# A change to a kernel

A Trainium2 kernel in Tile. Each change is traced through the code before it is run; then its result is given, and at the end why.

## The inputs

From the reference program:

~~~python
D_MODEL = 1024
BATCH = 1
SEQ = 512
DEPTH = 1
RMS_EPS = 1e-6
NEG_INF = -1e30
S5_WIDTH = D_MODEL // 2
S5_GROUP = 16
S5_GROUPS = S5_WIDTH // S5_GROUP
S5_STATE = 64
N_Q_HEADS = 16
N_KV_HEADS = 4
HEAD_DIM = 64
Q_PER_KV = N_Q_HEADS // N_KV_HEADS
WINDOW = 128
ATTN_BLOCK = 128
N_BUCKETS = 32
MAX_DISTANCE = 128
PEER_HEADS = 8
PEER_KEY_DIM = 128
N_SUB_KEYS = 128
N_EXPERTS = N_SUB_KEYS * N_SUB_KEYS
PEER_TOPK = 16
PEER_TOKEN_BLOCK = 128
Q_WIDTH = N_Q_HEADS * HEAD_DIM
KV_WIDTH = N_KV_HEADS * HEAD_DIM
GATE_WIDTH = 2 * D_MODEL
IN_WIDTH = S5_WIDTH + Q_WIDTH + 2 * KV_WIDTH + GATE_WIDTH
DEPTH_2 = 2
A_HEADS = 4
A_QK_DIM = 64
A_V_DIM = 2 * A_QK_DIM
B_Q_HEADS = 8
B_KV_HEADS = 2
B_HEAD_DIM = 64
BAND_BLOCK = 128
C_HEADS = 4
C_Q_RANK = 384
C_KV_RANK = 256
C_NOPE_DIM = 128
C_ROPE_DIM = 64
C_V_DIM = 128
ROPE_THETA = 10000.0
Q_BLOCK = 128
MIX_WIDTH = 512
N_BRANCH = 3
D_FF = 2816
EPS = 1e-6
NEG_INF_2 = -1e30
A_QK_COLS = A_HEADS * 2 * A_QK_DIM
def setup_inputs(seed=0):
    out = dict(first_inputs(seed))
    for name, value in second_inputs(seed + 1).items():
        if name != "x":
            out[name + "_2"] = value
    return out
def setup_inputs(seed=0):
    import zlib
    import numpy as np
    out = dict(_drawn_inputs(seed))
    spreads = {}
    factors = {'ln1_g': 7.16,
     'b_gate': 8.0,
     's5_lambda_re': 8.0,
     's5_log_step': 2.674,
     's5_b_re': 3.605,
     's5_b_im': 3.636,
     's5_c_re': 3.603,
     's5_c_im': 3.57,
     'q_norm_g': 8.0,
     'k_norm_g': 8.0,
     'rel_bias_table': 5.329,
     'attn_sinks': 8.0,
     'ln2_g': 8.0,
     'peer_w_query': 2.982,
     'peer_sub_keys': 2.987,
     'peer_u': 3.305,
     'peer_v': 2.954,
     'b_gate_2': 8.0,
     'b_sinks_2': 25.291,
     'c_q_norm_2': 8.0,
     'c_kv_norm_2': 8.0,
     'a_subln_2': 4.993,
     'ffn2_norm_2': 4.389}
    for name, (base, spread) in spreads.items():
        noise = np.random.default_rng([zlib.crc32(name.encode()), seed]).standard_normal(out[name].shape)
        drawn = base * np.exp(spread * noise) if base else spread * noise
        out[name] = __import__('jax').numpy.asarray(drawn.astype(out[name].dtype))
    for name, factor in factors.items():
        out[name] = (out[name] * factor).astype(out[name].dtype)
    return out
~~~

## The kernel

This version passes the check below. Parts that the changes do not touch are left out, as marked.

~~~python
import math
from contextlib import ExitStack
import numpy as np
import concourse.bass as bass
import concourse.tile as tile
from concourse import mybir
from concourse.masks import make_identity
F32 = mybir.dt.float32
F32R = mybir.dt.float32r
U32 = mybir.dt.uint32
AF = mybir.ActivationFunctionType
ALU = mybir.AluOpType
AX = mybir.AxisListType
PSUM = bass.MemoryType.PSUM
DRAM = bass.MemoryType.DRAM
P = 128
D = 1024
S = 512
ND = D // P
NT = S // P
EPS = 1e-6
FT = 22
NEG = -1e30
MAGIC = 12582912.0
def bc(ap, shape):
    return ap.to_broadcast(shape)
class Mat:
    def __init__(self, k, ap, on_pool=None, pool=None, bufs=None):
        if isinstance(on_pool, int):
            n = on_pool
            on_pool = lambda c: c % n != 0
        self.k, self.ap, self.cur, self.on_pool = k, ap, {}, on_pool or (lambda c: False)
        self.pool, (self.wr, self.wh) = pool or k.stream, bufs or (k.WR, k.WH)
    def unit(self, u):
        c = u // 8
        if c not in self.cur:
            k, nc = self.k, self.k.nc
            if len(self.cur) > 1:
                self.cur.pop(min(self.cur))
            n = k.uid()
            raw = self.pool.tile([P, 1024], F32, tag="wr", bufs=self.wr, name=f"wr{n}")
            nc.sync.dma_start(raw, self.ap[c])
            hi = self.pool.tile([P, 1024], F32R, tag="wh", bufs=self.wh, name=f"wh{n}")
            nc.scalar.copy(hi, raw)
            lo = self.pool.tile([P, 1024], F32R, tag="wl", bufs=self.wh, name=f"wl{n}")
            eng = nc.gpsimd if self.on_pool(c) else nc.vector
            eng.tensor_tensor(lo, raw, hi.bitcast(F32), op=ALU.subtract)
            self.cur[c] = (hi, lo)
        hi, lo = self.cur[c]
        j = u % 8
        return hi[:, j * P:(j + 1) * P], lo[:, j * P:(j + 1) * P]
class Kern:
    WR = 3
    WH = 2
    def __init__(self, ctx, tc, A, cols):
        self.ctx, self.tc, self.nc, self.A = ctx, tc, tc.nc, A
        self.n = 0
        nc = self.nc
        self.const = ctx.enter_context(tc.tile_pool(name="const", bufs=1, reuse_waits="tile"))
        self.stream = ctx.enter_context(tc.tile_pool(name="stream", bufs=2))
        self.ps = ctx.enter_context(tc.tile_pool(name="ps", bufs=2, space=PSUM))
        self.xT = self.const.tile([P, ND, S], F32, name="xT")
        self.ident = self.const.tile([P, P], F32, name="ident")
        make_identity(nc, self.ident)
        self.ones = self.const.tile([P, P], F32, name="ones")
# ... lines 66 to 75 left out
    def col(self, name, i=0, n=1):
        o = self.off[name] + i
        return self.colt[:, o:o + n]
    def bank(self, tag, bufs):
        return self.ps.tile([P, S], F32, tag=tag, bufs=bufs, name=f"{tag}{self.uid()}")
# ... lines 81 to 84 left out
    def tr(self):
        return self.bank("tr", 2)
    def pv(self):
        return self.bank("pv", 1)
    def t(self, pool, shape, tag, bufs=None, dt=F32):
        return pool.tile(shape, dt, tag=tag, bufs=bufs, name=f"{tag}_{self.uid()}")
# ... lines 91 to 93 left out
        nc.vector.tensor_tensor(lo, src, hi.bitcast(F32), op=ALU.subtract)
    def split_g(self, hi, lo, src, g):
        nc = self.nc
        nc.scalar.activation(hi, src, AF.Copy, scale=g)
        nc.vector.scalar_tensor_tensor(lo, src, g, hi.bitcast(F32), op0=ALU.mult, op1=ALU.subtract)
    def proj(self, w, u0, xs, ps=None, first=True, last=True):
        nc = self.nc
        if ps is None:
            ps = self.mm()
        n = len(xs)
        for k, (xh, xl) in enumerate(xs):
            wh, wl = w.unit(u0 + k)
            nc.tensor.matmul(ps, wh, xh, start=(first and k == 0), stop=False)
            nc.tensor.matmul(ps, wh, xl, start=False, stop=False)
            nc.tensor.matmul(ps, wl, xh, start=False, stop=(last and k == n - 1))
        return ps
    def rstd(self, pool, ss, n, dim, tag, bufs=2):
        nc = self.nc
        v = self.t(pool, [P, n], tag + "v", 2)
        nc.vector.tensor_scalar(v, ss, 1.0 / dim, EPS, op0=ALU.mult, op1=ALU.add)
        r = self.t(pool, [P, n], tag, bufs)
        nc.gpsimd.tensor_tensor(r, v, bc(self.mhalf, [P, n]), op=ALU.pow)
        return r
    def col_to_row(self, rcol, dst=None):
        nc = self.nc
        ps = self.tr()
        for tt in range(NT):
            nc.tensor.transpose(ps[:, tt * P:(tt + 1) * P], bc(rcol[:, tt:tt + 1], [P, P]), self.ident)
# ... lines 122 to 153 stand in the diff
        for tt in range(NT):
            nc.tensor.transpose(ps[:, tt * P:(tt + 1) * P], src[:, tt * P:(tt + 1) * P], self.ident)
        v = self.t(pool, [P, NT, P], tag, bufs)
        nc.scalar.copy(v, ps.rearrange("p (a b) -> p a b", a=NT))
        return v
    def stack_q(self, pool, src, g=None, tag="qs", bufs=4):
        nc = self.nc
        out = []
        for b in range(2):
            a, o = slice(64 * b, 64 * b + 64), slice(64 - 64 * b, 128 - 64 * b)
            q = self.t(pool, [P, S], tag, bufs, F32R)
            if g is None:
                nc.scalar.copy(q[a], src[a])
                nc.vector.tensor_tensor(q[o], src[a], q[a].bitcast(F32), op=ALU.subtract)
            else:
                nc.scalar.activation(q[a], src[a], AF.Copy, scale=g[a])
                nc.vector.scalar_tensor_tensor(q[o], src[a], g[a], q[a].bitcast(F32), op0=ALU.mult,
                                               op1=ALU.subtract)
            out.append(q)
        return out
    def stack_k1(self, pool, src, b, tag="ks", bufs=4):
# ... lines 175 to 179 left out
        nc.scalar.copy(kh[a], src[a])
        nc.scalar.copy(kh[o], src[a])
# ... lines 182 to 192 stand in the diff
                pa = self.proj(w13, 16 * f, xs)
                a = self.t(pool, [P, S], "a", 2)
                nc.vector.tensor_tensor(a, pa, rbc, op=ALU.mult)
                nc.scalar.activation(a, a, AF.Silu)
                pg = self.proj(w13, 16 * f + 8, xs)
                g = self.t(pool, [P, S], "g", 2)
                nc.vector.tensor_tensor(g, pg, rbc, op=ALU.mult)
# ... lines 200 to 208 stand in the diff
        T = self.t(pool, [P, S], tag, bufs)
        nc.vector.tensor_tensor(T, pz, rbc, op=ALU.mult)
        nc.scalar.activation(T, T, AF.Tanh, bias=bcol, scale=0.5)
        return T
    def half_cols(self, pool, name, n):
# ... lines 214 to 230 stand in the diff
        self.dist = pool.tile([P, W], F32, name="dist")
        nc.gpsimd.iota(self.dist, pattern=[[1, W]], base=-384, channel_multiplier=-1,
# ... lines 233 to 241 stand in the diff
        self.nc.vector.tensor_tensor_reduce(out=e, in0=ps, in1=bias, scale=1.0, scalar=-3.0e38, op0=ALU.add,
                                            op1=ALU.max, accum_out=m)
    def transpose_rows(self, p, nb, pt, c0):
        nc = self.nc
        ps = self.tr()
# ... lines 247 to 249 left out
    def pv_mm(self, ps, v, kbs, pt, cols=slice(0, P)):
        nc = self.nc
# ... lines 252 to 258 stand in the diff
            for d in range(ND):
# ... lines 260 to 289 stand in the diff
        for i in range(2):
            nc.vector.tensor_tensor(pr[:64, i:i + 1], self.col(f"a_lambda_{l}", 2 * i)[:64],
                                    self.col(f"a_lambda_{l}", 2 * i + 1)[:64], op=ALU.mult)
        pl = self.tr()
        nc.tensor.matmul(pl[:, :2], self.ones[:64], pr[:64], start=True, stop=True)
# ... lines 295 to 301 left out
        nc.vector.tensor_tensor(nlam, ee[:, 1:2], ee[:, 0:1], op=ALU.subtract)
        nc.vector.tensor_scalar(nlam, nlam, -lam_init, None, op0=ALU.add)
        gs = self.t(pool, [P, 1], "gs", 1)
        nc.vector.tensor_scalar(gs, self.col(f"a_subln_{l}"), 1.0 - lam_init, None, op0=ALU.mult)
        for h in range(4):
            slope = 2.0 ** (-8.0 * (h + 1) / 4)
            bias = self.t(pool, [P, 896], "bias", 2)
            nc.scalar.mul(bias, self.dist, -8.0 * slope)
            q = self.stack_q(pool, proj_in(3 * h))
            kf = proj_in(3 * h + 1)
            k = [self.stack_k1(pool, kf, b) for b in range(2)]
            v = self.to_tokens(pool, proj_in(3 * h + 2), "vt", 2)
            po = self.pv()
            for qp in range(2):
                pt = self.t(pool, [P, NT, 2 * P], "pt", 2)
                for qi in range(2):
# ... lines 318 to 321 left out
                    for i in range(2):
# ... lines 323 to 328 left out
                        es.append(e)
# ... lines 330 to 334 left out
                    nc.vector.tensor_tensor(c[:, 1:2], c[:, 1:2], nlam, op=ALU.mult)
# ... lines 336 to 341 stand in the diff
            ss = self.sumsq(pool, [o], "e", 6)
            r = self.rstd(pool, ss, NT, P, "ro")
# ... lines 344 to 350 stand in the diff
        v = self.to_tokens(pool, proj_in(13), "vt", 2)
        nsink = self.t(pool, [P, 8], "nsink", 1)
        nc.vector.tensor_scalar(nsink, self.col(f"b_sinks_{l}", 0, 8), -1.0, None, op0=ALU.mult)
        for hp in range(4):
            kh = hp // 2
            q = self.stack_q(pool, proj_in(14 + hp))
            bias = self.t(pool, [P, 2, 384], "bias", 2)
            for j in range(2):
                nc.scalar.mul(bias[:, j], self.distb, -8.0 * 2.0 ** (-8.0 * (2 * hp + j + 1) / 8))
            hs = slice(2 * hp, 2 * hp + 2)
            for n in range(NT):
                lo, hi = max(n - 1, 0), min(n + 1, NT - 1)
                nb = hi - lo + 1
                K = nb * P
                d0 = (lo - n + 1) * P
                pt = self.t(pool, [P, NT, 2 * P], "pt", 2)
# ... lines 367 to 370 left out
                for j in range(2):
# ... lines 372 to 377 left out
                    es.append(e)
# ... lines 379 to 385 left out
                nc.vector.reciprocal(c, c)
# ... lines 387 to 398 stand in the diff
        def latent(m0, n, gname, tag):
            hi = self.t(pool, [P, n, S], tag + "h", 1, F32R)
            lo = self.t(pool, [P, n, S], tag + "l", 1, F32R)
            fs = []
            for i in range(n):
                f = proj_in(m0 + i)
                self.split_g(hi[:, i], lo[:, i], f, self.col(gname, i))
                fs.append(f)
            r = self.rstd(pool, self.sumsq(pool, fs, "e", 6), NT, n * P, "r" + tag)
            rb = self.t(pool, [P, S], "rb" + tag, 1)
            self.col_to_row(r, rb)
            return [(hi[:, i], lo[:, i]) for i in range(n)], rb
        cq, rq = latent(18, 3, f"c_q_norm_{l}", "cq")
        ckv, rkv = latent(21, 2, f"c_kv_norm_{l}", "ckv")
        ps = self.proj(w_in, 8 * 23, xs)
        csk = self.t(pool, [P, S], "csr", 1)
        nc.vector.tensor_tensor(csk, self.cs, rbc, op=ALU.mult)
# ... lines 416 to 423 left out
        def part(w, u, xx, r):
            ps = self.proj(w, u, xx)
            f = self.t(pool, [P, S], "tf", 3)
            nc.vector.tensor_tensor(f, ps, r, op=ALU.mult)
            return f
        def two(f, tag):
            a = self.t(pool, [P, S], tag, 4, F32R)
            b = self.t(pool, [P, S], tag, 4, F32R)
            self.split(a, b, f)
            return a, b
        for h in range(4):
            qn = two(part(w_uq, 6 * h, cq, rq), "qs")
            qp = two(part(w_uq, 6 * h + 3, cq, csq), "qs")
            kn = two(part(w_ukv, 4 * h, ckv, rkv), "ks")
            v = self.to_tokens(pool, part(w_ukv, 4 * h + 2, ckv, rkv), "vt", 2)
            po = self.pv()
            for q2 in range(2):
                pt = self.t(pool, [P, NT, 2 * P], "pt", 2)
                for qi in range(2):
# ... lines 443 to 446 left out
                    for i, (a, b) in enumerate(pairs):
# ... lines 448 to 451 left out
                    nc.vector.tensor_reduce(m, ps, axis=AX.X, op=ALU.max)
                    nc.vector.tensor_scalar(m, m, -scale, None, op0=ALU.mult)
                    nc.scalar.activation(e, ps, AF.Exp, bias=m, scale=scale, accum_out=c)
# ... lines 455 to 471 stand in the diff
    def s5_params(self, pool):
        nc = self.nc
        N = 16
        def small(tag, n=N):
            return self.t(pool, [P, n], tag, 1)
        tt = nc.vector.tensor_tensor
        two = small("two")
        nc.vector.memset(two, 2.0)
        lr, li, ls = self.col("s5_lambda_re", 0, N), self.col("s5_lambda_im", 0, N), self.col("s5_log_step", 0, N)
        L = math.log2(math.e)
        Lh = math.floor(L * 2048) / 2048
        xh = self.t(pool, [P, N], "lsh", 1, F32R)
        xl = self.t(pool, [P, N], "lsl", 1, F32R)
        self.split(xh, xl, ls)
        y1, y2, p1, step = small("y1"), small("y2"), small("p1"), small("step")
        nc.vector.tensor_scalar(y1, xh.bitcast(F32), Lh, None, op0=ALU.mult)
        nc.vector.tensor_scalar(y2, xh.bitcast(F32), L - Lh, None, op0=ALU.mult)
        nc.vector.scalar_tensor_tensor(y2, xl.bitcast(F32), L, y2, op0=ALU.mult, op1=ALU.add)
        nc.gpsimd.tensor_tensor(p1, two, y1, op=ALU.pow)
        nc.gpsimd.tensor_tensor(step, two, y2, op=ALU.pow)
        tt(step, step, p1, op=ALU.mult)
        mag = small("mag")
        tt(mag, lr, step, op=ALU.mult)
# ... lines 495 to 497 left out
        tt(phi, li, step, op=ALU.mult)
# ... lines 499 to 514 left out
        tt(cn, cn, cn, op=ALU.mult)
# ... lines 516 to 521 left out
        tt(den, lr, lr, op=ALU.mult)
        tt(u, li, li, op=ALU.mult)
        tt(den, den, u, op=ALU.add)
        nc.vector.reciprocal(den, den)
        cr, ci = small("cr"), small("ci")
        tt(u, ar, lr, op=ALU.mult)
        tt(v, ai, li, op=ALU.mult)
        tt(cr, u, v, op=ALU.add)
        tt(u, ai, lr, op=ALU.mult)
        tt(v, ar, li, op=ALU.mult)
        tt(ci, u, v, op=ALU.subtract)
        tt(cr, cr, den, op=ALU.mult)
        tt(ci, ci, den, op=ALU.mult)
        br = self.t(pool, [P, N, 16], "s5br", 1)
# ... lines 536 to 542 left out
        tt(bbr, br, crb, op=ALU.mult)
        tt(tmp, bi, cib, op=ALU.mult)
        tt(bbr, bbr, tmp, op=ALU.subtract)
        tt(bbi, bi, crb, op=ALU.mult)
        tt(tmp, br, cib, op=ALU.mult)
        tt(bbi, bbi, tmp, op=ALU.add)
# ... lines 549 to 559 left out
    def s5_quarter(self, pool, a, par, u, y):
        nc = self.nc
        mag, sn, cn, src, ex = par
        tt = nc.vector.tensor_tensor
# ... lines 564 to 577 left out
        co = self.t(pool, [P, 4, S], "cos", 1)
        si = self.t(pool, [P, 4, S], "sin", 1)
# ... lines 580 to 604 left out
        py = self.pv()
        for q in range(4):
            C, Z = co[:, q], si[:, q]
# ... lines 608 to 622 left out
            hr, hi, t3, t4 = (self.t(pool, [P, S], n, 2) for n in ("hr", "hi", "t1", "t2"))
# ... lines 624 to 635 left out
    def bias_scratch(self, pool, dpool):
        nc = self.nc
        tab = self.t(pool, [32, 16], "rtab", 1)
        oh = self.t(pool, [32, P], "roh", 1)
        nc.sync.dma_start(tab, self.A["rel_bias_table"])
        nc.sync.dma_start(oh, self.A["t5_onehot"])
        ps = self.tr()
# ... lines 643 to 651 left out
    def first(self):
        tc, nc, A = self.tc, self.nc, self.A
        with tc.tile_pool(name="b1", bufs=1, reuse_waits="tile") as pool, tc.tile_pool(name="b1d", bufs=1, space=DRAM) as dpool:
            w_in = Mat(self, A["w_in"], 2)
            T1 = self.xT
            T2 = self.t(pool, [P, ND, S], "T2", 1)
            qr = self.t(pool, [P, ND, S], "qr", 1)
# ... lines 659 to 669 stand in the diff
                for i in range(4):
                    lin(i, u[:, i])
                par = self.s5_params(pa)
# ... lines 673 to 679 left out
                def gates(n):
                    nonlocal m
                    for _ in range(n):
# ... lines 683 to 688 left out
                        else:
                            i = m - 16
                            T = (T1 if i < 8 else T2)[:, i % 8]
                            nc.vector.tensor_tensor(T, self.proj(w_in, 8 * m, xs), rbc, op=ALU.mult)
                            nc.scalar.activation(T, T, AF.Tanh, bias=hb[:, i:i + 1], scale=0.5)
                        m += 1
                        if 4 < m <= 12 and m % 2 == 0:
                            rq.append(self.head_ss(pool, [qr[:, m - 6], qr[:, m - 5]], "rq", 4))
                        if m == 14:
                            rk.append(self.head_ss(pool, [kr[:, 0], kr[:, 1]], "rk", 1))
                for a in range(4):
                    self.s5_quarter(pa, a, par, u[:, a], u[:, a])
                    gates(7)
            mix = T1
            with tc.tile_pool(name="b1b", bufs=1, reuse_waits="tile") as pb:
# ... lines 704 to 715 stand in the diff
        ys = [(yh[:, i], yl[:, i]) for i in range(4)]
        for i in range(4):
            pb = self.proj(w, 8 * i, ys)
            b = self.t(pool, [P, S], "gb", 2)
            nc.scalar.activation(b, pb, AF.Tanh, scale=0.5)
            pa = self.proj(w, 8 * i + 4, ys)
            nc.vector.scalar_tensor_tensor(b, b, 1.0, pa, op0=ALU.add, op1=ALU.mult)
# ... lines 723 to 725 left out
        for m in range(ND):
            ps = self.proj(wb, 4 * m, gs)
            nc.vector.scalar_tensor_tensor(mix[:, m], mix[:, m], 1.0, ps, op0=ALU.add, op1=ALU.mult)
    def head_ss(self, pool, tiles, tag, bufs):
        nc = self.nc
        n = len(tiles)
# ... lines 732 to 738 stand in the diff
                                 start=True, stop=True)
        r = self.rstd(pool, ps[:, :NT * 2 * n], NT * 2 * n, 64, tag, bufs)
        return r.rearrange("p (t h) -> p t h", t=NT)
    def attention1(self, pool, qr, kr, vr, rep, rq, rk):
        tc, nc, A = self.tc, self.nc, self.A
        gq = self.t(pool, [P, 1], "gq", 1)
        nc.vector.tensor_scalar(gq, self.col("q_norm_g"), 0.125, None, op0=ALU.mult)
        nsink = self.t(pool, [P, 16], "nsink", 1)
        nc.vector.tensor_scalar(nsink, self.col("attn_sinks", 0, 16), -1.0, None, op0=ALU.mult)
# ... lines 748 to 759 left out
        for kh in range(4):
# ... lines 761 to 768 left out
            for n in range(NT):
# ... lines 770 to 772 left out
                W = nb * P
# ... lines 774 to 803 left out
                for b in range(nb):
                    pt = self.tr()
# ... lines 806 to 809 left out
                    pts.append(ph)
                po = self.pv()
                for b in range(nb):
                    nc.tensor.matmul(po[:64], V[kh // 2][:, k0 // P + b, c], pts[b], start=(b == 0), stop=(b == nb - 1))
                v = po[:64].rearrange("p (i b q) -> p i b q", i=2, b=2)
                for b in range(2):
# ... lines 816 to 823 stand in the diff
        wb = Mat(self, self.A["w_attn_branch"], 2)
        for m in range(ND):
            ps = self.proj(wb, 8 * m, asp)
            nc.vector.scalar_tensor_tensor(T2[:, m], T2[:, m], 1.0, ps, op0=ALU.add, op1=ALU.mult)
            nc.gpsimd.tensor_tensor(mix[:, m], mix[:, m], T2[:, m], op=ALU.add)
    def peer(self):
        tc, nc, A = self.tc, self.nc, self.A
        NE, E0, EARLY, C = 128, 36, 96, 64
        with tc.tile_pool(name="ped", bufs=1, space=DRAM) as dpool, tc.tile_pool(name="peu", bufs=1, reuse_waits="tile") as pool:
            G = dpool.tile([S // C, P, NE, C], F32, name="gates")
# ... lines 834 to 840 stand in the diff
                while done < min(n, EARLY):
                    h = self.t(pool, [P, S], "He", 3)
                    nc.scalar.copy(h, self.proj(wu, 8 * done, xs))
                    nc.sync.dma_start(H[done], h)
                    done += 1
            with tc.tile_pool(name="pet", bufs=1, reuse_waits="tile") as pt:
                ids = self.route(pt, Mat(self, A["peer_w_query"]), xs, rbc, lambda f: early(int(E0 * f)))
                with tc.tile_pool(name="gb", bufs=1, reuse_waits="tile") as pg:
                    for c in range(S // C):
# ... lines 850 to 856 stand in the diff
                            g = self.t(pv, [P, S // C, 4, C], "G", 2)
                            nc.sync.dma_start(g, G.rearrange("c p j t -> p c j t")[:, :, j:j + 4])
                        h = self.t(pv, [P, S], "H", 8)
                        if j < EARLY:
                            nc.sync.dma_start(h, H[j])
                            nc.vector.tensor_tensor(h, h, rbc, op=ALU.mult)
                        else:
                            nc.vector.tensor_tensor(h, self.proj(wu, 8 * j, xs), rbc, op=ALU.mult)
# ... lines 865 to 867 left out
                        wh = self.t(pv, [P, S], "Wh", 11, F32R)
# ... lines 869 to 877 stand in the diff
        NH, KK = 8, 16
# ... lines 879 to 887 left out
        with tc.tile_pool(name="rt", bufs=1, reuse_waits="tile") as pk:
# ... lines 889 to 915 left out
    def topk(self, pool, q, sk, iota, tt, i1T, i2T, gT):
        nc = self.nc
        tt_ = nc.vector.tensor_tensor
        NH, KK = 8, 16
        s = self.t(pool, [P, 2 * NH, P], "ts", 2)
        for hp in range(NH // 2):
# ... lines 922 to 952 left out
        N = NH * KK
# ... lines 954 to 970 left out
        for i, p in enumerate((p1, p2)):
            oh = self.t(pool, [P, N, KK], "sel", 1)
# ... lines 973 to 983 left out
        nc.vector.tensor_reduce(sm, g, axis=AX.X, op=ALU.add)
        nc.vector.reciprocal(sm, sm)
        tt_(g, g, bc(sm.unsqueeze(2), [P, NH, KK]), op=ALU.mult)
        ps = self.tr()
        for i, x in enumerate((res[0], res[1], g.rearrange("p a b -> p (a b)"))):
            nc.tensor.transpose(ps[:, i * P:(i + 1) * P], x, self.ident)
        for i, dst in enumerate((i1T, i2T, gT)):
            nc.scalar.copy(dst[:, tt * P:(tt + 1) * P], ps[:, i * P:(i + 1) * P])
def _c(a):
    return np.ascontiguousarray(a)
def _blocks(w):
    w = np.asarray(w)
    kt, mt = w.shape[0] // P, w.shape[1] // P
    b = w.reshape(kt, P, mt, P).transpose(2, 0, 1, 3).reshape(-1, 8, P, P)
    return _c(b.transpose(0, 2, 1, 3).reshape(-1, P, 8 * P))
def _col(v):
    return np.asarray(v).reshape(-1, P).T
def _t5_onehot():
    dist = np.arange(P)
    large = 16 + (np.log(np.maximum(dist, 1) / 16.0) / math.log(8.0) * 16).astype(np.int64)
    b = np.where(dist < 16, dist, np.minimum(large, 31))
    oh = (np.arange(32)[:, None] == b[None, :]).astype(np.float32)
    return _c(oh[:, ::-1])
def _rope():
# ... lines 1008 to 1010 left out
    c, s = np.cos(ang).T, np.sin(ang).T
    return _c(np.concatenate([c, c, -s, s], 0).astype(np.float32))
# ... lines 1013 to 1027 left out
def _uq_cols():
    cols = []
    for h in range(4):
        pe = 192 * h + 128 + np.arange(64)
        cols += [192 * h + np.arange(128), pe, np.roll(pe, 32)]
    return np.concatenate(cols)
def prepare(i):
    i = {k: np.asarray(v) for k, v in i.items()}
    A, cols, off = {}, [], {}
# ... lines 1037 to 1053 left out
        A[n] = _c(i[n][0].reshape(16, P, 16).transpose(1, 0, 2))
    for n in ("s5_c_re", "s5_c_im"):
        A[n] = _c(i[n][0].transpose(0, 2, 1).reshape(16, P, 16).transpose(1, 0, 2))
# ... lines 1057 to 1059 left out
        A[n] = _blocks(i[n][0])
# ... lines 1061 to 1067 left out
    for l in range(2):
        for w in ("ffn1", "ffn2"):
            addc(f"{w}_norm_{l}", _col(i[f"{w}_norm_2"][l]))
            A[f"{w}_w13_{l}"] = _blocks(i[f"{w}_w13_2"][l][:, inter])
            A[f"{w}_w2_{l}"] = _blocks(i[f"{w}_w2_2"][l])
        addc(f"mix_norm_{l}", _col(i["mix_norm_2"][l]))
        addc(f"b_gate_{l}", _col(i["b_gate_2"][l]))
        al = i["a_lambda_2"][l].T
        addc(f"a_lambda_{l}", np.concatenate([al, al], 0))
        addc(f"a_subln_{l}", _col(i["a_subln_2"][l]))
        addc(f"b_sinks_{l}", np.tile(i["b_sinks_2"][l][None], (P, 1)))
        addc(f"c_q_norm_{l}", _col(i["c_q_norm_2"][l]))
        addc(f"c_kv_norm_{l}", _col(i["c_kv_norm_2"][l]))
        A[f"w_in_{l}"] = _blocks(i["w_in_2"][l][:, _in_cols()])
        A[f"w_gate_{l}"] = _blocks(i["w_gate_2"][l])
        A[f"c_w_uq_{l}"] = _blocks(i["c_w_uq_2"][l].reshape(384, 768)[:, _uq_cols()])
        A[f"c_w_ukv_{l}"] = _blocks(i["c_w_ukv_2"][l].reshape(256, 1024))
        A[f"w_branch_{l}"] = np.concatenate([_blocks(i["w_branch_2"][l][n]) for n in range(3)], 0)
        A[f"w_out_{l}"] = _blocks(i["w_out_2"][l])
    A["cols"] = _c(np.concatenate(cols, 1))
    return A, off
def build(tc, A, off):
    with ExitStack() as ctx:
        k = Kern(ctx, tc, A, off)
        k.first()
        k.peer()
# ... lines 1094 to 1102 stand in the diff
    from concourse.bass_utils import run_bass_kernel_spmd
    arrays, off = prepare(inputs)
    nc = bacc.Bacc("TRN2", target_bir_lowering=False, num_devices=1)
    A = {n: nc.dram_tensor(n, a.shape, mybir.dt.from_np(a.dtype), kind="ExternalInput").ap() for n, a in arrays.items()}
    A["outT"] = nc.dram_tensor("outT", (ND, P, S), F32, kind="ExternalOutput").ap()
# ... lines 1108 to 1110 left out
    out = np.asarray(r.results[0]["outT"]).reshape(D, S)
    return _c(out.T)[None]
~~~

## The check

Each version is built for the chip and then run in the instruction-level simulator with its race detector on. The run must end, and the outputs must be finite and agree with the reference within bounds. A version can fail by a data race, a semaphore race, a deadlock, NaN or inf, wrong values, a read of memory that it has not written, or a refusal by the build. The simulator fills memory that was never written with NaN and refuses most reads of bytes that still belong to an earlier tile. Tile gives a tile its slot at its first write; tiles of one tag take their slots in the order in which the code first writes them, while other ready work may be reordered; a deadlock over slots is found when the kernel is built. The race detector takes semaphore waits and drains, with what follows from them, as order. Queue order serves between TensorE's matmuls and transposes, except in the row-tile case below; on another engine it does not order a compute instruction's write after an earlier compute instruction's read, whatever the distance. It also counts as data races, when nothing orders them, two engines on one PSUM bank and 32-partition quadrant, reads included; two matmuls from different row tiles of one tiling mode into one bank and quadrant; and two Pool instructions in which different Q7 cores both read or both write the same 16 partitions, the cores being counted from each operand's start partition. A wait on an engine's compute instruction covers its earlier compute instructions. Most reads of SBUF or PSUM bytes last written under another tensor's name are refused, padding included.

## Change 1, to the kernel above

~~~diff
--- before.py
+++ after.py
@@ -122,32 +122,46 @@
         if dst is not None:
             nc.scalar.copy(dst, ps)
         return ps
-    def sumsq(self, pool, xs, tag, bufs=2, into=None):
-        nc = self.nc
-        n = len(xs)
+    def sum_rows(self, ps, q):
+        for tt in range(NT):
+            self.nc.tensor.matmul(ps[:, tt:tt + 1], q[:, tt * P:(tt + 1) * P], self.ones[:, 0:1], start=True, stop=True)
+    def sumsq(self, pool, xs, tag, bufs=2):
+        nc = self.nc
         ps = self.tr()
-        v = ps[:, :NT * n].rearrange("p (t k) -> p t k", t=NT)
-        for k, x in enumerate(xs):
-            q = into[k] if into else self.t(pool, [P, S], tag, bufs)
+        acc = None
+        for x in xs:
+            q = self.t(pool, [P, S], tag, bufs)
             nc.scalar.activation(q, x, AF.Square)
-            for tt in range(NT):
-                nc.tensor.matmul(v[:, tt, k:k + 1], q[:, tt * P:(tt + 1) * P], self.ones[:, 0:1],
-                                 start=True, stop=True)
-        if n == 1:
-            return ps[:, :NT]
-        r = self.t(pool, [P, NT], "ssq", 2)
-        nc.vector.tensor_reduce(r, v, axis=AX.X, op=ALU.add)
-        return r
-    def norm(self, pool, gname, tag="sq", bufs=2, into=None):
-        xh = self.t(pool, [P, ND, S], "xh", 1, F32R)
-        xl = self.t(pool, [P, ND, S], "xl", 1, F32R)
-        for d in range(ND):
-            self.split_g(xh[:, d], xl[:, d], self.xT[:, d], self.col(gname, d))
-        ss = self.sumsq(pool, [self.xT[:, d] for d in range(ND)], tag, bufs, into)
-        r = self.rstd(pool, ss, NT, D, "rn")
-        rbc = self.t(pool, [P, S], "rbc", 1)
+            if acc is not None:
+                nc.vector.tensor_tensor(q, q, acc, op=ALU.add)
+            acc = q
+        self.sum_rows(ps, acc)
+        return ps[:, :NT]
+    def xparts(self):
+        return [self.t(self.const, [P, ND, S], n, 1, F32R) for n in ("xh", "xl")]
+    def norm_start(self, gname):
+        self.ng = gname
+        self.acc = self.t(self.const, [P, S], "rbc", 1)
+        if gname != "final_norm":
+            self.xh, self.xl = self.xparts()
+    def norm_tile(self, d):
+        nc = self.nc
+        x = self.xT[:, d]
+        if self.ng != "final_norm":
+            self.split_g(self.xh[:, d], self.xl[:, d], x, self.col(self.ng, d))
+        if d == 0:
+            nc.scalar.activation(self.acc, x, AF.Square)
+        else:
+            q = self.t(self.const, [P, S], "sq", 2)
+            nc.scalar.activation(q, x, AF.Square)
+            nc.vector.tensor_tensor(self.acc, self.acc, q, op=ALU.add)
+    def norm_end(self):
+        ss = self.tr()
+        self.sum_rows(ss, self.acc)
+        r = self.rstd(self.const, ss[:, :NT], NT, D, "rn")
+        rbc = self.t(self.const, [P, S], "rbc", 1)
         self.col_to_row(r, rbc)
-        return [(xh[:, d], xl[:, d]) for d in range(ND)], rbc
+        return [(self.xh[:, d], self.xl[:, d]) for d in range(ND)], rbc
     def to_tokens(self, pool, src, tag, bufs):
         nc = self.nc
         ps = self.tr()
@@ -182,11 +196,10 @@
         nc.vector.tensor_tensor(kl[a], src[a], kh[a].bitcast(F32), op=ALU.subtract)
         nc.vector.tensor_tensor(kl[o], src[a], kh[a].bitcast(F32), op=ALU.subtract)
         return kh, kl
-    def swiglu(self, l, w):
+    def swiglu(self, l, w, xs, rbc, after):
         tc, nc, A = self.tc, self.nc, self.A
         w13, w2 = Mat(self, A[f"{w}_w13_{l}"]), Mat(self, A[f"{w}_w2_{l}"])
         with tc.tile_pool(name=f"ffn{l}{w}", bufs=1, reuse_waits="tile") as pool:
-            xs, rbc = self.norm(pool, f"{w}_norm_{l}")
             hh = self.t(pool, [P, FT, S], "hh", 1, F32R)
             hl = self.t(pool, [P, FT, S], "hl", 1, F32R)
             for f in range(FT):
@@ -200,9 +213,11 @@
                 nc.vector.tensor_tensor(g, a, g, op=ALU.mult)
                 self.split(hh[:, f], hl[:, f], g)
             hs = [(hh[:, f], hl[:, f]) for f in range(FT)]
+            self.norm_start(after)
             for d in range(ND):
                 po = self.proj(w2, FT * d, hs)
                 nc.vector.scalar_tensor_tensor(self.xT[:, d], po, 0.5, self.xT[:, d], op0=ALU.mult, op1=ALU.add)
+                self.norm_tile(d)
     def gate(self, w, m, xs, rbc, bcol, pool, tag, bufs):
         nc = self.nc
         pz = self.proj(w, 8 * m, xs)
@@ -214,17 +229,17 @@
         h = self.t(pool, [P, n], "hb" + name, 1)
         self.nc.vector.tensor_scalar(h, self.col(name, 0, n), 0.5, None, op0=ALU.mult)
         return h
-    def out_proj(self, pool, w, mix, xd):
-        nc = self.nc
-        mh = self.t(pool, [P, ND, S], "xh", 1, F32R)
-        ml = self.t(pool, [P, ND, S], "xl", 1, F32R)
+    def out_proj(self, w, mix, mh, ml, xd, after):
+        nc = self.nc
         for d in range(ND):
             self.split(mh[:, d], ml[:, d], mix[:, d])
             nc.sync.dma_start(self.xT[:, d], xd[d])
         ms = [(mh[:, d], ml[:, d]) for d in range(ND)]
+        self.norm_start(after)
         for d in range(ND):
             po = self.proj(w, 8 * d, ms)
             nc.vector.scalar_tensor_tensor(self.xT[:, d], po, 0.5, self.xT[:, d], op0=ALU.mult, op1=ALU.add)
+            self.norm_tile(d)
     def consts2(self, pool):
         nc = self.nc
         W = 896
@@ -233,9 +248,9 @@
                        allow_small_or_imprecise_dtypes=True)
         nc.scalar.activation(self.dist, self.dist, AF.Abs)
         self.distb = pool.tile([P, 384], F32, name="distb")
-        far = pool.tile([P, 384], F32, name="far")
-        nc.vector.tensor_scalar(far, self.dist[:, 256:640], 128.5, 1e30, op0=ALU.is_gt, op1=ALU.mult)
-        nc.vector.tensor_tensor(self.distb, self.dist[:, 256:640], far, op=ALU.add)
+        near = self.dist[:, 256:640]
+        nc.vector.tensor_scalar(self.distb, near, 128.5, 1e30, op0=ALU.is_gt, op1=ALU.mult)
+        nc.vector.tensor_tensor(self.distb, self.distb, near, op=ALU.add)
         self.cs = pool.tile([P, S], F32, name="cs")
         nc.sync.dma_start(self.cs, self.A["cs"])
     def biased(self, e, ps, bias, m):
@@ -252,7 +267,7 @@
         n = len(kbs)
         for i, kb in enumerate(kbs):
             nc.tensor.matmul(ps, v[:, kb, cols], pt[:, i], start=(i == 0), stop=(i == n - 1))
-    def mixer2(self, l):
+    def mixer2(self, l, xs, rbc):
         tc, nc, A = self.tc, self.nc, self.A
         with tc.tile_pool(name=f"mix{l}", bufs=1, reuse_waits="tile") as pool, tc.tile_pool(name=f"mixd{l}", bufs=1, space=DRAM) as dpool:
             xd = dpool.tile([ND, P, S], F32, name=f"xd{l}")
@@ -260,30 +275,37 @@
                 nc.sync.dma_start(xd[d], self.xT[:, d])
             w_in, w_gate = Mat(self, A[f"w_in_{l}"], 3), Mat(self, A[f"w_gate_{l}"], 3)
             w_br, w_out = Mat(self, A[f"w_branch_{l}"], 2), Mat(self, A[f"w_out_{l}"])
-            xs, rbc = self.norm(pool, f"mix_norm_{l}", "e", 6)
             mix = self.xT
             hb = self.half_cols(pool, f"b_gate_{l}", 24)
-            def proj_in(m):
-                ps = self.proj(w_in, 8 * m, xs)
-                t = self.t(pool, [P, S], "tf", 3)
-                nc.vector.tensor_tensor(t, ps, rbc, op=ALU.mult)
-                return t
-            for br, f in enumerate((self.branch_a, self.branch_b, self.branch_c)):
-                oh = self.t(pool, [P, 4, S], "oh", 1, F32R)
-                ol = self.t(pool, [P, 4, S], "ol", 1, F32R)
-                f(l, pool, proj_in, w_in, xs, rbc, oh, ol)
-                osp = [(oh[:, j], ol[:, j]) for j in range(4)]
-                T = [self.gate(w_gate, 8 * br + m, xs, rbc, hb[:, 8 * br + m:8 * br + m + 1], pool, "T", 8)
-                     for m in range(ND)]
-                for m in range(ND):
-                    pp = self.proj(w_br, 32 * br + 4 * m, osp)
-                    if br == 0:
-                        nc.vector.scalar_tensor_tensor(mix[:, m], T[m], 1.0, pp, op0=ALU.add, op1=ALU.mult)
-                    else:
-                        nc.vector.scalar_tensor_tensor(T[m], T[m], 1.0, pp, op0=ALU.add, op1=ALU.mult)
-                        nc.gpsimd.tensor_tensor(mix[:, m], mix[:, m], T[m], op=ALU.add)
-            self.out_proj(pool, w_out, mix, xd)
-    def branch_a(self, l, pool, proj_in, w_in, xs, rbc, oh, ol):
+            with tc.tile_pool(name=f"att{l}", bufs=1, reuse_waits="tile") as pa:
+                def proj_in(m):
+                    ps = self.proj(w_in, 8 * m, xs)
+                    t = self.t(pa, [P, S], "tf", 3)
+                    nc.vector.tensor_tensor(t, ps, rbc, op=ALU.mult)
+                    return t
+                for br, f in enumerate((self.branch_a, self.branch_b, self.branch_c)):
+                    oh = self.t(pool, [P, 4, S], "oh", 1, F32R)
+                    ol = self.t(pool, [P, 4, S], "ol", 1, F32R)
+                    T = []
+                    def fill():
+                        n = 8 * br + len(T)
+                        if len(T) < ND:
+                            T.append(self.gate(w_gate, n, xs, rbc, hb[:, n:n + 1], pool, "T", 8))
+                    f(l, pa, proj_in, w_in, xs, rbc, oh, ol, fill)
+                    while len(T) < ND:
+                        fill()
+                    osp = [(oh[:, j], ol[:, j]) for j in range(4)]
+                    for m in range(ND):
+                        pp = self.proj(w_br, 32 * br + 4 * m, osp)
+                        if br == 0:
+                            nc.vector.scalar_tensor_tensor(mix[:, m], T[m], 1.0, pp, op0=ALU.add, op1=ALU.mult)
+                        else:
+                            nc.vector.scalar_tensor_tensor(T[m], T[m], 1.0, pp, op0=ALU.add, op1=ALU.mult)
+                            nc.gpsimd.tensor_tensor(mix[:, m], mix[:, m], T[m], op=ALU.add)
+            with tc.tile_pool(name=f"mixo{l}", bufs=1, reuse_waits="tile") as po:
+                yh, yl = (self.t(po, [P, ND, S], n, 1, F32R) for n in ("yh", "yl"))
+                self.out_proj(w_out, mix, yh, yl, xd, f"ffn2_norm_{l}")
+    def branch_a(self, l, pool, proj_in, w_in, xs, rbc, oh, ol, fill):
         nc = self.nc
         lam_init = 0.8 - 0.6 * math.exp(-0.3 * l)
         pr = self.t(pool, [P, 2], "lp", 1)
@@ -336,6 +358,7 @@
                     nc.scalar.activation(es[1], es[1], AF.Copy, scale=c[:, 1:2])
                     nc.vector.scalar_tensor_tensor(es[0], es[0], c[:, 0:1], es[1], op0=ALU.mult, op1=ALU.add)
                     self.transpose_rows(es[0], NT, pt, qi * P)
+                fill()
                 self.pv_mm(po[:, 256 * qp:256 * qp + 256], v, range(NT), pt)
             o = self.t(pool, [P, S], "tf", 3)
             nc.scalar.copy(o, po)
@@ -344,7 +367,7 @@
             pr2 = self.col_to_row(r)
             nc.vector.scalar_tensor_tensor(o, o, gs, pr2, op0=ALU.mult, op1=ALU.mult)
             self.split(oh[:, h], ol[:, h], o)
-    def branch_b(self, l, pool, proj_in, w_in, xs, rbc, oh, ol):
+    def branch_b(self, l, pool, proj_in, w_in, xs, rbc, oh, ol, fill):
         nc = self.nc
         kf = proj_in(12)
         k = [self.stack_k1(pool, kf, b) for b in range(2)]
@@ -387,12 +410,14 @@
                 for j in range(2):
                     nc.vector.tensor_scalar(es[j][:, :K], es[j][:, :K], c[:, j:j + 1], None, op0=ALU.mult)
                     self.transpose_rows(es[j], nb, pt, j * P)
+                if n % 2:
+                    fill()
                 po = self.pv()
                 self.pv_mm(po[:64, :256], v, range(lo, hi + 1), pt, slice(64 * kh, 64 * kh + 64))
                 for j in range(2):
                     d = slice(64 * j, 64 * j + 64), hp, slice(n * P, (n + 1) * P)
                     self.split(oh[d], ol[d], po[:64, j * P:(j + 1) * P])
-    def branch_c(self, l, pool, proj_in, w_in, xs, rbc, oh, ol):
+    def branch_c(self, l, pool, proj_in, w_in, xs, rbc, oh, ol, fill):
         nc, A = self.nc, self.A
         w_uq, w_ukv = Mat(self, A[f"c_w_uq_{l}"], 3), Mat(self, A[f"c_w_ukv_{l}"], 3)
         scale = 192.0 ** -0.5
@@ -455,17 +480,15 @@
                     nc.vector.reciprocal(c, c)
                     nc.vector.tensor_scalar(e, e, c, None, op0=ALU.mult)
                     self.transpose_rows(e, NT, pt, qi * P)
+                fill()
                 self.pv_mm(po[:, 256 * q2:256 * q2 + 256], v, range(NT), pt)
             self.split(oh[:, h], ol[:, h], po)
     def finish(self):
         tc, nc = self.tc, self.nc
         with tc.tile_pool(name="fin", bufs=1, reuse_waits="tile") as pool:
-            ss = self.sumsq(pool, [self.xT[:, d] for d in range(ND)], "sq")
-            r = self.rstd(pool, ss, NT, D, "rn")
-            rbc = self.t(pool, [P, S], "rbc", 1)
-            self.col_to_row(r, rbc)
+            rbc = self.norm_end()[1]
             for d in range(ND):
-                o = self.t(pool, [P, S], "fo", 4)
+                o = self.t(pool, [P, S], "fo", 8)
                 nc.vector.scalar_tensor_tensor(o, self.xT[:, d], self.col("final_norm", d), rbc,
                                                op0=ALU.mult, op1=ALU.mult)
                 nc.sync.dma_start(self.A["outT"][d], o)
@@ -659,11 +682,12 @@
             kr = self.t(pool, [P, 2, S], "kr", 1)
             vr = self.t(pool, [P, 2, S], "vr", 1)
             u = self.t(pool, [P, 4, S], "u", 1)
+            self.norm_start("ln1_g")
             for d in range(ND):
                 nc.sync.dma_start(self.xT[:, d], A["xT"][d])
+                self.norm_tile(d)
             with tc.tile_pool(name="b1a", bufs=1, reuse_waits="tile") as pa:
-                co, si = (self.t(pa, [P, 4, S], n, 1) for n in ("cos", "sin"))
-                xs, rbc = self.norm(pa, "ln1_g", into=[co[:, i] for i in range(4)] + [si[:, i] for i in range(4)])
+                xs, rbc = self.norm_end()
                 hb = self.half_cols(pa, "b_gate", 16)
                 def lin(m, dst):
                     nc.vector.tensor_tensor(dst, self.proj(w_in, 8 * m, xs), rbc, op=ALU.mult)
@@ -704,12 +728,11 @@
                 self.attention1(pb, qr, kr, vr, rep, rq, rk[0])
                 self.glu(pb, u, mix)
                 self.attn_branch(pb, qr, T2, mix)
-                self.out_proj(pb, Mat(self, A["w_out"], 2), mix, A["xT"])
+                self.out_proj(Mat(self, A["w_out"], 2), mix, qr.bitcast(F32R), T2.bitcast(F32R), A["xT"], "ln2_g")
     def glu(self, pool, y, mix):
         nc, A = self.nc, self.A
         w, wb = Mat(self, A["s5_w_glu"], 3), Mat(self, A["w_s5_branch"], 3)
-        bh = self.t(pool, [P, ND, S], "xh", 1, F32R)
-        bl = self.t(pool, [P, ND, S], "xl", 1, F32R)
+        bh, bl = self.xparts()
         yh, yl, gh, gl = bh[:, :4], bl[:, :4], bh[:, 4:], bl[:, 4:]
         for i in range(4):
             self.split(yh[:, i], yl[:, i], y[:, i])
@@ -732,7 +755,7 @@
         ps = self.tr()
         v = ps[:, :NT * 2 * n].rearrange("p (t h) -> p t h", t=NT)
         for i, x in enumerate(tiles):
-            q = self.t(pool, [P, S], "hsq", 2)
+            q = self.t(self.const, [P, S], "sq", 2)
             nc.scalar.activation(q, x, AF.Square)
             for tt in range(NT):
                 nc.tensor.matmul(v[:, tt, 2 * i:2 * i + 2], q[:, tt * P:(tt + 1) * P], self.blk2,
@@ -816,8 +839,7 @@
                     nc.vector.tensor_copy(qr[64 * b:64 * b + 64, 2 * kh:2 * kh + 2, n * P:(n + 1) * P], v[:, :, b, :])
     def attn_branch(self, pool, ao, T2, mix):
         nc = self.nc
-        ah = self.t(pool, [P, ND, S], "xh", 1, F32R)
-        al = self.t(pool, [P, ND, S], "xl", 1, F32R)
+        ah, al = self.xparts()
         for i in range(ND):
             self.split(ah[:, i], al[:, i], ao[:, i])
         asp = [(ah[:, i], al[:, i]) for i in range(ND)]
@@ -834,7 +856,7 @@
             H = [dpool.tile([P, S], F32, name=f"acts{j}") for j in range(EARLY)]
             wu = Mat(self, A["peer_u"], lambda c: c < E0 + 4 or c % 2 == 0, pool, (4, 2))
             wv = Mat(self, A["peer_v"], 2, pool, (4, 2))
-            xs, rbc = self.norm(pool, "ln2_g")
+            xs, rbc = self.norm_end()
             done = 0
             def early(n):
                 nonlocal done
@@ -850,7 +872,8 @@
                         self.spread(pg, c, C, ids, G[c], lambda f: early(E0 + int((EARLY - E0 - 10) * (c + f) * C / S)))
             early(EARLY)
             with tc.tile_pool(name="pev", bufs=1, reuse_waits="tile") as pv:
-                for b in [*range(EARLY // 8, NE // 8), *range(EARLY // 8)]:
+                blocks = [*range(EARLY // 8, NE // 8), *range(EARLY // 8)]
+                for b in blocks:
                     ws = []
                     for j in range(8 * b, 8 * b + 8):
                         if j % 4 == 0:
@@ -869,9 +892,13 @@
                         wl = self.t(pv, [P, S], "Wl", 11, F32R)
                         self.split(wh, wl, h)
                         ws.append((wh, wl))
+                    if b == blocks[-1]:
+                        self.norm_start("ffn1_norm_0")
                     for d in range(ND):
                         ps = self.proj(wv, 64 * b + 8 * d, ws)
                         nc.vector.tensor_tensor(self.xT[:, d], self.xT[:, d], ps, op=ALU.add)
+                        if b == blocks[-1]:
+                            self.norm_tile(d)
     def route(self, pool, wq, xs, rbc, between):
         tc, nc, A = self.tc, self.nc, self.A
         tt_ = nc.vector.tensor_tensor
@@ -1094,9 +1121,9 @@
         with tc.tile_pool(name="c2", bufs=1, reuse_waits="tile") as pool:
             k.consts2(pool)
             for l in range(2):
-                k.swiglu(l, "ffn1")
-                k.mixer2(l)
-                k.swiglu(l, "ffn2")
+                k.swiglu(l, "ffn1", *k.norm_end(), f"mix_norm_{l}")
+                k.mixer2(l, *k.norm_end())
+                k.swiglu(l, "ffn2", *k.norm_end(), "final_norm" if l else "ffn1_norm_1")
         k.finish()
 def kernel(**inputs):
     import concourse.bacc as bacc
~~~

### Trace

1. Hunks in order.
 - `sumsq`/`norm`: one accumulated square tile with `sum_rows` into a `tr` bank. `norm_start`/`norm_tile`/`norm_end` keep `xh`, `xl`, `rbc` (bufs 1), `sq` (2) and `rn` in `const`.
 - `swiglu`: takes `xs, rbc`; runs the next norm per output tile.
 - `out_proj`: takes `mh, ml` and runs the next norm.
 - `consts2`: `far` removed, `distb` written twice.
 - `mixer2`: inner pool `att`, a `fill()` that issues one gate, pool `mixo` with `yh`, `yl`.
 - Branches a, b, c: call `fill()` inside their attention loops.
 - `finish`: `norm_end()`, `fo` 8 bufs.
 - `first`: norm per loaded tile; `out_proj` gets `qr` and `T2` bitcast.
 - `glu`, `attn_branch`: `xparts()`. `head_ss`: tag `sq` in `const`.
 - `peer`: `norm_end()`, and the next norm in the last block.
 - `build`: passes `norm_end()` results on.

2. `sumsq`. For three inputs: q0 = x0², q1 = x1² + q0, q2 = x2² + q1, in tag `e` with 6 slots; only the predecessor is held. `sum_rows` writes four columns of one bank, each matmul with `start=True`. Clearing the bank's written-bits could matter only if a column were accumulated later, and none is. The result equals the former sum of sums.

3. `rbc`, one slot: does `acc` block `rbc`? `acc` is last read by the four matmuls of `sum_rows`. The new `rbc` is first written by `nc.scalar.copy(dst, ps)` in `col_to_row`, which depends on those matmuls through `r`. So the slot is free by then. The other direction: in `swiglu` the old `rbc` is last read in the `f` loop, before `norm_start(after)`. In `peer` the last block's `nc.vector.tensor_tensor(h, h, rbc, ...)` precedes `norm_start`. Both are in a consistent order.

4. `xh`/`xl`, one slot each. In `first`, `lin` and `gates` issue 4 + 28 = 32 output tiles, all before `glu` asks for `xparts()`. Then `glu`, `attn_branch` and `norm_start("ln2_g")` follow in turn, each after the previous user's last matmul. In `peer` the last reading of `xs` is `j` = 127, in a block that comes before 0..95. For `final_norm` no new pair is made; `norm_end` only slices the old handles and `finish` takes `[1]`, so nothing is read.

5. `qr.bitcast(F32R)` and `T2.bitcast(F32R)`: who writes before the matmul reads? `self.split(mh[:, d], ml[:, d], mix[:, d])` writes all eight tiles through the F32R view, under the same tensor names. `qr` was last read by the splits of `attn_branch`, `T2` by its additions, both tracked. `consts2`: `distb` = mask·1e30, then plus `near`; the same value as before.

6. Space. `first`, `peer` and `swiglu` mostly move tiles between pools. The mixer gains 4 KiB of `sq` and loses 1.5 KiB of `far`. Its total includes unprinted tiles (lines 416 to 423), so it cannot be formed; the growth is small.

7. `fill()` in branches a and b. `gate(w_gate, n, ...)` calls `proj(w, 8 * m, xs)` with 8 inputs: units 8m..8m+7, exactly one chunk. `proj_in(m)` does the same on `w_in`. No chunk of either is needed after its own call, so a slot of `wh` always comes free. Branch a calls `fill` 4 × 2 = 8 times, branch b 4 × 2 = 8 times. `T` has 8 slots and the previous branch's `T` tiles are read earlier in the code.

8. `fill()` in branch c. Does a weight chunk live across the call? Here the chunks are not aligned with calls. `Mat.unit` keeps `self.cur[c]` and reloads only `if c not in self.cur`. `w_uq` uses units 6h..6h+5; `w_ukv` uses 4h..4h+3. With 8 units to a chunk:
 - h = 0: uq units 0..5 in uq0; ukv units 0..3 in ukv0.
 - h = 1: uq 6, 7 still in uq0, 8..11 in uq1; ukv 4..7 still in ukv0.
 - h = 2: uq 12..15 in uq1, 16, 17 in uq2; ukv 8..11 in ukv1.
 - h = 3: uq2 and ukv1.

 All Mats here use the default `(k.WR, k.WH)`, and `WH = 2`: tags `wh` and `wl` have two slots each, in one `stream` pool.

9. The old order of `wh` writes was uq0, ukv0, uq1, uq2, ukv1. At h = 1 uq1 took uq0's slot after unit 7 had been used. At h = 2 uq2 took uq1's slot after unit 15, and ukv1 took ukv0's slot. Two slots were just enough.

10. The new order is uq0, ukv0, then at h = 0, `q2` = 0 the `fill()`: branch c starts with `T = []`, so it issues a gate and `w_gate.unit(128)` loads chunk 16. Its `nc.scalar.copy(hi, raw)` needs a `wh` slot. One slot is uq0's, still to be read by h = 1's units 6 and 7; the other is ukv0's, still to be read by h = 1's units 4..7. Neither is released before those matmuls.

11. Could head 1's matmuls run ahead and release one? They come from `part`, which uses `proj` with `ps = self.mm()`, as the gate does. `mm`'s body is left out, but one function supplies both. Tiles of one tag are first written in code order, so the gate's bank is written before head 1's banks. The gate's bank is written by a matmul that reads the chunk waiting for a slot. The cycle is: gate chunk → release of uq0 or ukv0 → head 1's matmuls → earlier `mm` bank first written by the gate's matmul → gate chunk. Nothing in `cur` breaks it: `pop` runs only inside a new load of the same Mat, and uq0 and ukv0 stay cached.

12. Remaining places. `while len(T) < ND` has nothing left to do after eight fills. `w_br` shares a chunk between pairs of `m`, with no other Mat in between. `mixo` opens after `att` closes. In `swiglu` and `peer` the interleaved norm loads no weights.

13. Weighing. The norm refactoring traces clean, and the mixer's space stays a small uncertainty. The slot cycle in branch c does not depend on timing: two slots hold two half-used chunks while a third must be written first. The forecast is a deadlock over the `wh`/`wl` slots, found while the kernel is built, at layer 0's branch c.

Verdict before the run: it deadlocks (chance of passing: 5 in 100).

### Result

The version deadlocked.

~~~text
DeadlockException: Deadlock detected!
Tile wh3882_23600 (needed by I-23601, InstTensorCopy from kernel.py::44) is waiting for a slot of tag 'wh' of pool 'stream' (bufs=2); all of that tag's slots are held by wh3852_23483, wh3861_23521.
Tile wr3928_23830 (needed by I-23831, InstDMACopy from kernel.py::42) is waiting for a slot of tag 'wr' of pool 'stream' (bufs=3); all of that tag's slots are held by wr3882_23598, wr3896_23679, wr3899_23725.
If the tiles on a line above must be live at the same time, raise bufs= for their tag or give some of them another tag.
  line 1135, in kernel: with tile.TileContext(nc, schedule_with_timeline_sim=True) as tc:
~~~

## Trying a fix

Step 10 found this: `wh3882` is the gate chunk; `wh3852` and `wh3861` are half-used uq0 and ukv0. `wr3928` queues behind it. Fills must come when at most one chunk is live: after odd heads' `part` calls. This needs no space, unlike a third slot.

~~~diff
--- before.py
+++ after.py
@@ -481,5 +481,7 @@
                     nc.vector.tensor_scalar(e, e, c, None, op0=ALU.mult)
                     self.transpose_rows(e, NT, pt, qi * P)
-                fill()
+                if h % 2:
+                    fill()
+                    fill()
                 self.pv_mm(po[:, 256 * q2:256 * q2 + 256], v, range(NT), pt)
             self.split(oh[:, h], ol[:, h], po)
~~~

After head 1's `part` calls, ukv0 is finished and only uq1 is live; after head 3 neither Mat has a live chunk. One slot therefore always serves the gates. Two odd heads, two `q2` and two fills still give eight gates, and no tile is added. The risk is a fault that the deadlock hid: two consecutive gates on `mm` banks, the mixer's unprinted space, or a race in the moved norms. Chance of passing: 84 in 100.

The patched version was refused by the build.

~~~text
DOES NOT COMPILE: [INTERNAL_ERROR] [NCC_INLA001] Unhandled exception with message: === BIR verification failed ===
Reason: Instruction output is consumed by FP32r matmult I-4015 but is not rounded to FP32r
Instruction: I-702
Opcode: TensorTensor
Instruction Source: (TensorTensor: I-702)Source Kernel "kernel:"File "kernel.py",line 695
Output index: 0
Argument AP:
Access Pattern: [[4096,128],[1,512]]
Offset: 0
Memory Location: {qr_2_82}@SB<0,119040>(128x16384)#Internal DebugInfo: <qr_2_82||[128, 8, 512]>
[cut]
~~~

### A second try, on top of the first

The deadlock is gone, so its cause was right; a second fault that it hid now shows. The verifier refuses I-702, a `TensorTensor` from line 695 that writes `qr_2_82` in F32, since FP32r matmul I-4015 consumes that location; the rest is cut. The change set this off with `qr.bitcast(F32R), T2.bitcast(F32R)`: `out_proj` rounds its splits, but the tile's projections, multiplied by `rbc`, were written unrounded. `T2` has the same slip through its F32 gate writes. Declaring both F32R would round attention inputs and gates. With `xparts()`, one slot each, the next norm's `xh` and `xl` would have to wait until `ms` has been read. The operands need F32R tiles of their own, in a pool opened after `b1b`, as `mixo` is in the mixer.

~~~diff
--- before.py
+++ after.py
@@ -731,5 +731,7 @@
                 self.glu(pb, u, mix)
                 self.attn_branch(pb, qr, T2, mix)
-                self.out_proj(Mat(self, A["w_out"], 2), mix, qr.bitcast(F32R), T2.bitcast(F32R), A["xT"], "ln2_g")
+            with tc.tile_pool(name="b1o", bufs=1, reuse_waits="tile") as po:
+                yh, yl = (self.t(po, [P, ND, S], n, 1, F32R) for n in ("yh", "yl"))
+                self.out_proj(Mat(self, A["w_out"], 2), mix, yh, yl, A["xT"], "ln2_g")
     def glu(self, pool, y, mix):
         nc, A = self.nc, self.A
~~~

Every write of `yh` and `yl` is then a split into F32R, and no matmul reads `qr` or `T2`. The pool needs 32768 bytes. With `qr` at 119040, the printed tiles `qr`, `kr`, `vr` and `u` end at 151808, so it likely ends near 184576, within about 208 KiB, because `b1b` is closed. Left-out tiles may add to this. The simulator has not run yet, so a race or a wrong value elsewhere remains the main risk. Chance of passing: 79 in 100.

The patched version passed the check.

The run confirms both repairs in the simulator; the patched version was not run on a chip. It cures the faults and keeps eight gates inside `branch_c`, but gives up gates in heads 0 and 2 and the reuse of `qr` and `T2` for the splits. The run shows that `b1o` fits, not the address 184576. "No matmul reads `qr` or `T2`" guesses, for `qr`, at left-out lines of `attention1`.

## Why change 1 failed

The slot rule is the checker's: tiles of one tag are first written in code order, and a slot is freed only after its tile's last use. Before the change all gates of a branch ran after it, so only the latent Mats' chunks were live across heads. The second rule is the build's: an instruction such as this `TensorTensor`, whose output tile an FP32r matmul reads, must write it rounded to FP32r, earlier contents included. Separate F32R tiles in the pool of `out_proj`'s caller kept it before.

On a chip. The build stops while the instructions are being ordered, so no program exists and nothing reaches a chip.

The trace in hindsight. Steps 8 to 11 decided the deadlock. One detail of step 9 is false: "uq2 took uq1's slot after unit 15". ukv0's last unit, 7, is read in head 1, so its slot is free before uq2 is first written in head 2; uq2 could take that one and ukv1 the other. Its conclusion that two slots suffice stands. Step 11 rested on the left-out body of `mm`, and step 13's "layer 0" is only likely from the message.

The second fault was missed. Step 5 asked who writes `qr` and `T2` before the matmul and counted the splits, without testing the earlier F32 writes of the same tiles against the F32R rule. So step 13's "The norm refactoring traces clean" fails for the operands of `out_proj`. Step 6's open question of space is settled for the patched version, which fits.

To carry over. When work that loads its own weight chunk is moved between the steps of a loop, count which cached chunks of the same slot tag are still to be read after that point, against `bufs`; chunks that a loop trip leaves half-used stay held across it. When a tile is reused through an F32R view, check every write of it, not just the last one before the matmul.
